# A change to a kernel

A Trainium2 kernel in raw Bass. Each change is traced through the code before it is run; then its result is given, and at the end why.

## The inputs

From the reference program:

~~~python
D_MODEL = 1024
BATCH = 1
SEQ = 1024
DEPTH = 1
N_BRANCHES = 4
BRANCH_WIDTH = D_MODEL // 4
RMS_EPS = 1e-6
CONV_WIDTH = 4
GLA_HEADS = 4
GLA_DV = BRANCH_WIDTH // GLA_HEADS
GLA_DK = GLA_DV // 2
GLA_RANK = 16
GLA_GATE_NORM = 16.0
GLA_CHUNK = 64
GLA_QK_W = GLA_HEADS * GLA_DK
GLA_V_W = GLA_HEADS * GLA_DV
LRU_WIDTH = BRANCH_WIDTH
LRU_BLOCKS = 4
LRU_C = 8.0
DIFF_HEADS = 4
DIFF_DV = BRANCH_WIDTH // DIFF_HEADS
DIFF_DH = DIFF_DV // 2
DIFF_QK_W = DIFF_HEADS * 2 * DIFF_DH
DIFF_V_W = DIFF_HEADS * DIFF_DV
Q_BLOCK = 128
GDN_HEADS = 4
GDN_DK = BRANCH_WIDTH // GDN_HEADS
GDN_DV = BRANCH_WIDTH // GDN_HEADS
GDN_CHUNK = 64
GDN_QK_W = GDN_HEADS * GDN_DK
GDN_V_W = GDN_HEADS * GDN_DV
IN_SPLITS = (GLA_QK_W, GLA_QK_W, GLA_V_W, GLA_V_W, 2 * GLA_RANK,
             LRU_WIDTH, LRU_WIDTH,
             DIFF_QK_W, DIFF_QK_W, DIFF_V_W,
             2 * GDN_QK_W + GDN_V_W, GDN_V_W, 4 * GDN_HEADS)
D_IN = sum(IN_SPLITS)
MEM_LEN = 256
XATTN_HEADS = 4
TOP_K = 2
~~~

The reference program's inputs, by name, type and shape:

~~~text
x: float32 [1, 1024, 1024]
mem: float32 [1, 256, 1024]
mix_norm: float32 [1, 1024]
w_in: float32 [1, 1024, 3120]
gla_lr_up: float32 [1, 2, 16, 128]
gla_lr_bias: float32 [1, 2, 128]
gla_norm: float32 [1, 64]
lru_conv_w: float32 [1, 4, 256]
lru_conv_b: float32 [1, 256]
lru_w_a: float32 [1, 2, 4, 64, 64]
lru_b_a: float32 [1, 2, 256]
lru_w_x: float32 [1, 2, 4, 64, 64]
lru_b_x: float32 [1, 2, 256]
lru_lambda: float32 [1, 2, 256]
diff_lq1: float32 [1, 32]
diff_lk1: float32 [1, 32]
diff_lq2: float32 [1, 32]
diff_lk2: float32 [1, 32]
diff_norm: float32 [1, 64]
gdn_conv_w: float32 [1, 4, 768]
gdn_a_log: float32 [1, 2, 4]
gdn_dt_bias: float32 [1, 2, 4]
gdn_norm: float32 [1, 64]
merge_w: float32 [1, 4, 1024, 1024]
merge_b: float32 [1, 4, 1024]
branch_up: float32 [1, 4, 256, 1024]
mix_out: float32 [1, 1024, 1024]
xattn_norm: float32 [1, 1024]
mem_norm: float32 [1, 1024]
xattn_wq: float32 [1, 1024, 1024]
xattn_wkv: float32 [1, 1024, 2048]
xattn_wo: float32 [1, 1024, 1024]
moe_norm: float32 [1, 1024]
moe_w_group: float32 [1, 1024, 4]
moe_b_group: float32 [1, 4]
moe_w_expert: float32 [1, 1024, 32]
moe_b_expert: float32 [1, 32]
moe_w1: float32 [1, 32, 1024, 512]
moe_w3: float32 [1, 32, 1024, 512]
moe_w2: float32 [1, 32, 512, 1024]
final_norm: float32 [1024]
~~~

## The kernel

This version passes the check below. Parts that the changes do not touch are left out, as marked.

~~~python
import math
from contextlib import ExitStack
import concourse.bass as bass
from concourse import mybir
P = 128
T = 1024
D = 1024
KT = D // P
TT = T // P
NH = 4
WS = 256.0
GSCALE = 1 / 16
# ... lines 13 to 19 stand in the diff
NG = 4
GE = NE // NG
DE = D // 2
KE = DE // P
# ... lines 24 to 44 left out
C_LBA = 44
C_LBX = 48
# ... lines 47 to 58 left out
    def mark(self, *key):
        self.n += 1
        assert key not in self.found, (self.name, key)
        self.found[key] = self.n
        return self.sem, 1
    def at(self, *key):
        if self.known is None:
            return self.sem, 1
        return self.sem, self.known[self.name][key]
    def last(self):
        return self.sem, self.n
def plan_panels(A):
# ... lines 71 to 73 left out
    def add(name, parts, groups):
        nk = max(k0 + s.shape[1] for s, k0, c0 in parts)
        panels.append(dict(name=name, parts=parts, nk=nk, groups=groups))
# ... lines 77 to 79 left out
    def tm(name):
        return [(name, tp) for tp in range(TT // 2)]
    def proj(name, col, groups):
        add(name, [(w_in[:, :, col:col + 256], 0, 0)], groups)
    def merge(i):
        mw = kview(A["merge_w"][i])
# ... lines 86 to 92 stand in the diff
            if (i, q) == (3, 0):
                add("late3", [(up[:, :, 128 * j:128 * j + 256], j - EARLY[0], 0) for j in EARLY[::2]],
                    [("up", 3, j, half) for j in EARLY for half in range(2)])
    def early(*qs):
        for q in qs:
            add(f"early{q}", [(kview(A["merge_w"][3])[:, :, q * 256:q * 256 + 256], 0, 0)],
                [("gate", 3, 2 * q + jt, half) for jt in range(2) for half in range(2)])
# ... lines 100 to 104 left out
    proj("gv", GV, tm("gv"))
    merge(1)
    proj("gog", GOG, tm("gog"))
    proj("dq", DQ, fm("dq", DQ))
    proj("dk", DK, fm("dk", DK))
    proj("dv", DV, tm("dv"))
    merge(0)
    proj("nq", NQKV, fm("nq", 0))
    proj("nk", NQKV + 256, fm("nk", 0))
# ... lines 114 to 130 left out
def plan_schedule(panels):
    order = []
    at = [0]
# ... lines 134 to 136 left out
    def dense(*names, between=()):
        parts = []
        for n in names:
            i = index[n]
            assert i == at[0], (n, panels[at[0]]["name"])
            at[0] += 1
            groups = panels[i]["groups"]
            total = sum(parts_of(k) for k in groups)
            chunks = panels[i + 1]["nk"] // 2 if i + 1 < len(panels) else 0
            made = p = 0
            for g, kind in enumerate(groups):
                for part in range(parts_of(kind)):
                    steps = []
                    while made < chunks and made * total * 3 <= p * chunks * 4:
                        steps.append(("conv", i + 1, made))
                        made += 1
                    steps.append(("mm", i, g, part))
                    p += 1
                    if part == parts_of(kind) - 1:
                        steps.append(("evac", i, g))
                    steps.extend(("merged_pair", tile, h) for tile, h in PAIRS_AT.get(kind[1:] + (part,) if kind[0] == "gate" else None, []))
                    parts.append(steps)
            parts[-1].extend(("conv", i + 1, j) for j in range(made, chunks))
        for step in between:
            if step is not None:
                order.append(step)
            elif parts:
                order.extend(parts.pop(0))
        for steps in parts:
            order.extend(steps)
    merge = lambda i: [f"merge{i}{q}" for q in range(4)] if i != 3 else ["merge30", "late3"] + [f"merge3{q}" for q in LATE[1:]]
# ... lines 168 to 175 left out
    dense("glr_nba", "gqk", "gv", between=lru)
# ... lines 177 to 183 left out
    dense(*merge(1), between=gla)
    dense("gog", "dq", "dk", "dv", between=[("fin", "gla")] + [None] * 16 + [("fin_gate", "gla")] + [None] * 6 + [("fin_tr", "gla")]
# ... lines 186 to 192 left out
            diff += [("diff_stack", u // TT + 1)]
        diff += [None] + [("diff_comb", u + 1)] * more + [("diff_pv", u)] + [None] * (u % 2)
    dense(*merge(0), between=diff)
    gdn = [("fin", "diff")] + [None] * 8 + [("gdn_scal",)] + [None] * 2 + [("fin_tr", "diff")] + [None] * 2 + [("gdn_gam",)] + [None] * 2 + [("gdn_rows",)] + [None] * 2
# ... lines 197 to 208 stand in the diff
        gdn += inv(0, p) + [None] * (2 + (p < 8)) + [("gdn_load", p - 5)] * (p < 7)
    gdn += [("gdn_back", 0)] + [None] * 6 + [("gdn_load_inv", 0), ("gdn_load_inv", 1), ("gdn_read", 1)] + [None] * 7
# ... lines 211 to 226 stand in the diff
    late += [None] * (64 - late.count(None)) + [("norm_stats", "x1", TT), None, ("norm_rows", "x1"), None]
    for tt in range(TT):
        late += [("norm_tile", "x1", tt)] + [None] * 3
    late += [None] * (64 + 32 + 18 - late.count(None))
# ... lines 231 to 234 left out
    dense(*[f"mix{q}" for q in range(4)], *[f"wk{q}" for q in range(4)], *[f"wv{q}" for q in range(4)],
          *[f"wq{q}" for q in range(4)], between=late)
    order.append(("experts_first",))
# ... lines 238 to 241 left out
    dense(*[f"wo{q}" for q in range(4)], between=first)
    order.extend([("x2_gain", 6), ("x2_ss", 1), ("x2_tile", 6), ("x2_tile", 7), ("x2_gain", 7), ("x2_stats", 1), ("x2_last",)])
    return order
def build(nc, A, out, known):
# ... lines 246 to 255 left out
    kind_of = [k for p in panels for k in p["groups"]]
    with ExitStack() as ctx:
        def sem(name):
            return ctx.enter_context(nc.semaphore(name))
        def counter(name):
            if name not in counters:
                counters[name] = Counter(sem(name), name, known)
            return counters[name]
        SB = ctx.enter_context(nc.sbuf_tensor("arena", [P, 52992], F32))
        PS = ctx.enter_context(nc.psum_tensor("psum", [P, 8, 512], F32))
        def f32(off, *shape):
            n = 1
            for s in shape:
                n *= s
            v = SB[:, off:off + n]
            if len(shape) == 2:
                v = v.rearrange("p (a b) -> p a b", b=shape[1])
            if len(shape) == 3:
                v = v.rearrange("p (a b c) -> p a b c", b=shape[1], c=shape[2])
            return v
# ... lines 276 to 285 left out
        at = [0]
# ... lines 287 to 303 left out
        SG_OFF = take(2048)
        SG = [f32(SG_OFF + 512 * s, 512) for s in range(4)]
        gain_row = f32(SG_OFF, D)
        BR = take(0)
# ... lines 308 to 324 left out
        half_b = scol(32)
# ... lines 326 to 382 left out
        UN = BR + 11776
        LQ_OFF = (UN, YP_OFF + 2048)
        LQ = [f32(o, 2048) for o in LQ_OFF]
        NLT = [[f32(o + 1024 * d, NH, P) for d in range(2)] for o in LQ_OFF]
# ... lines 387 to 393 stand in the diff
        GDIAG = [f32(UN + 5120 + 1024 * b, 32, 32) for b in range(2)]
        XZC = [f32(BR + 10752 + 512 * s, 16, 32) for s in range(2)]
        INV_OFF = (BR + 8192, BR + 2048)
        NU = [f32(o, 32, 32) for o in INV_OFF]
        NUT = [f32(o + 1024, 32, 32) for o in INV_OFF]
        RAW = [SB[:, o:o + 2056].rearrange("p (a b) -> p a b", b=1028) for o in (UN, BR + 8184)]
# ... lines 400 to 406 stand in the diff
        n_beta = scol(64)
        n_la = scol(64)
        n_t = [scol(64) for _ in range(4)]
# ... lines 410 to 415 left out
        GAS = n_gas.rearrange("p (d c h) -> p d c h", d=2, c=TT)
# ... lines 417 to 422 left out
        FIN = {
            "gla": dict(o=GO, gate=GOGT, tmp=GTMP, row=R_GLAN, scale=1.0, times=1.0, y=1),
            "diff": dict(o=DO, gate=None, tmp=DTMP, row=R_DIFFN, scale=0.8 / PSCALE, times=PSCALE, y=0),
            "gdn": dict(o=NO, gate=NZT, tmp=NTMP, row=R_GDNN, scale=1.0, times=1.0, y=1),
# ... lines 427 to 528 left out
        by_pool = [i for i, p in enumerate(panels) if p["name"] in ("lx", "lg", "merge01", "merge02", "merge03", "nq")]
        pool_chunks = [c for i in by_pool for c in range(chunk0[i], chunk0[i] + panels[i]["nk"] // 2)]
        def lo_of(c):
            return (pool_lo if c in pool_chunks else vec_lo).at(c)
        def emptied(g):
            kind = kind_of[g]
# ... lines 535 to 537 left out
        late = [n for n, k in enumerate(kind_of) if k[:2] == ("up", 3) and k[2] in EARLY]
        def bank_of(n):
            return PS[:, 2 + late.index(n) % 6 if n in late else n % 2, :]
        def bank_user(n):
            if n in late:
                return late[late.index(n) - 6] if late.index(n) >= 6 else -1
# ... lines 544 to 550 stand in the diff
        def added(n):
            return counter("pool_merge" if kind_of[n][1] == 0 else "vec_merge").at(n)
        def gate_of(n):
            return g_of[("gate",) + kind_of[n][1:]]
        def up_of(n):
            return g_of[("up",) + kind_of[n][1:]]
        early = [n for n in gates if kind_of[n][1] == 3 and kind_of[n][2] in EARLY]
        def early_gate(kind):
            return f32(BR + 4096 * kind[3] + 512 * kind[2], 512)
# ... lines 560 to 570 left out
        rows_out = sem("gdn_rows_out")
        gam_in = [sem(f"gdn_gam_in{s}") for s in range(2)]
# ... lines 573 to 575 left out
        inv_out = [sem(f"gdn_inv_out{b}") for b in range(2)]
# ... lines 577 to 613 left out
        def make_hi(e, m, half):
# ... lines 615 to 620 left out
            nc.scalar.activation(half_of(pieces(e, m)[0], half), half_of(XLAND[m], half), ACT.Copy, scale=WS).then_inc(w_hi[m], 1)
# ... lines 622 to 633 left out
        def _(pe):
            for step in schedule:
                what = step[0]
                if what == "mm":
# ... lines 638 to 641 left out
                    bank = bank_of(n)
                    kind = kind_of[n]
                    if part == 0 and kind[0] == "up":
                        pe.wait_ge(*counter("vec_fin").at("y", kind[1]))
# ... lines 646 to 668 left out
                elif what == "norm_tile":
# ... lines 670 to 674 left out
                    elif which == "mem":
                        pe.wait_ge(*counter("vec_fin").at("y", 3))
# ... lines 677 to 684 left out
                elif what == "lru_dir":
# ... lines 686 to 694 left out
                    for gate in range(2):
# ... lines 696 to 698 left out
                        mm.then_inc(*q.mark("gate", d, t, gate))
# ... lines 700 to 744 left out
                elif what == "gla_o":
# ... lines 746 to 749 left out
                    bank = PS[:, 7, 0:256]
                    if i:
                        pe.wait_ge(*(v if d else a).at("o", d, i - 1))
                    pe.wait_ge(*v.at("state", d, i))
# ... lines 754 to 843 left out
                    nc.tensor.transpose(PS[0:64, 6, 256:384], n_gas, ident).then_inc(*counter("pe_gdn").mark("rows"))
# ... lines 845 to 872 left out
                elif what == "gdn_c":
# ... lines 874 to 876 left out
                    for d in range(2):
# ... lines 878 to 920 left out
                        elif part == 5:
# ... lines 922 to 927 left out
                            if i:
                                pe.wait_ge(*v.at("state", i - 1, d))
# ... lines 930 to 1057 left out
            def product(bank, left, right, m, e, columns, done):
# ... lines 1059 to 1065 left out
                mm.then_inc(done, 1)
# ... lines 1067 to 1097 left out
            pe.wait_ge(*v.at("gates"))
            beyond(pe, block_beyond)
        @block.sync
        def _(sp):
            for step in schedule:
                if step[0] == "norm_stats" and step[1] == "x":
# ... lines 1104 to 1108 left out
                    sp.dma_start(rows, A["rows"].partition_broadcast(P)).then_inc(par_in, 16)
# ... lines 1110 to 1121 left out
                elif step[0] == "diff_stack":
                    h = step[1]
                    if h == 0:
                        sp.wait_ge(*counter("vec_evac").at(g_of["dk", 1, 1]))
                        sp.wait_ge(*counter("vec_fin").at("y", 0))
# ... lines 1127 to 1129 left out
                    for m in range(2):
                        rows_of = slice(64 * (h % 2) + 32 * m, 64 * (h % 2) + 32 * m + 32)
                        for j in range(4):
                            to = slice(32 * j, 32 * j + 32)
# ... lines 1134 to 1140 stand in the diff
                        sp.dma_start(early_gate(kind_of[n]), A["early_gates"][m]).then_inc(gate_in, 16)
                elif step[0] == "x_again":
                    tt = step[1]
                    if tt == 0:
                        sp.wait_ge(*counter("pe_fin").at("tr", "gdn", 1))
                        sp.wait_ge(*counter("vec_fin").at("y", 3))
                    sp.dma_start(X[:, tt, :], A["x"][tt * P:tt * P + P, :]).then_inc(x_again, 16)
                elif step[0] == "mem_again":
# ... lines 1149 to 1165 left out
            sp.dma_start(gain_row, A["gains"][4].partition_broadcast(P)).then_inc(gain_in, 16)
            def load(e, m, done):
                for half in range(2):
                    sp.wait_ge(w_lo[m], 2 * done - 1 + half)
# ... lines 1170 to 1182 left out
            sp.wait_ge(*counter("vec_route").at("gates"))
# ... lines 1184 to 1197 left out
        def _(act):
            S = nc.scalar
            for step in schedule:
                what = step[0]
                if what == "conv":
# ... lines 1203 to 1208 left out
                    S.activation(W[i % 2][0][:, 2 * j:2 * j + 2, 0:wide], LAND[c % NLAND][:, :, 0:wide],
                                 ACT.Copy, scale=WS).then_inc(*act_hi.mark(c))
                elif what == "evac":
                    i, g = step[1:]
                    n = gid[i, g]
                    kind = kind_of[n]
                    name = kind[0]
                    bank = bank_of(n)
# ... lines 1217 to 1223 stand in the diff
                        elif gate_no[n] >= 2:
                            act.wait_ge(*counter("vec_evac").at(up_of(gates[gate_no[n] - 2])))
                        if n == g_of["gate", 1, 0, 0]:
                            act.wait_ge(par_in, 16 * N_PAR)
                            S.activation(half_b, cols[:, C_MERGEB:C_MERGEB + 32], ACT.Copy, scale=0.5).then_inc(*counter("act_bias").mark("half"))
                            act.wait_ge(*counter("act_bias").at("half"))
                        S.activation(SG[gate_no[n] % 2], bank, ACT.Tanh, scale=0.5 / WS,
                                     bias=half_b[:, 8 * kind[1] + kind[2]:8 * kind[1] + kind[2] + 1]).then_inc(*e.mark(n))
                        if n in early:
                            act.wait_ge(*e.at(n))
                            S.dma_start(A["early_gates"][early.index(n)], SG[slot]).then_inc(gate_out[slot], 16)
                    elif name in ("wk", "wv", "wq"):
# ... lines 1236 to 1239 left out
                        if name == "wq":
                            dst = XQ[0][:, kind[1], kind[2] * 512:kind[2] * 512 + 512]
                            src = bank
                        else:
                            src = bank.rearrange("p (a b) -> p a b", a=2)
                            q = kind[1]
                            dst = XK[0][:, 2 * q:2 * q + 2, :] if name == "wk" else XV[0][:, :, q * 256:q * 256 + 256]
                        S.activation(dst, src, ACT.Copy, scale=1 / WS).then_inc(*e.mark(n))
# ... lines 1248 to 1258 left out
                    elif name != "up":
# ... lines 1260 to 1266 left out
                        elif name in ("lx", "nq", "nk", "nv"):
                            base = LXP if name == "lx" else RAW_OF[name]
                            dst, src = base[:, kind[1], 2 + kind[2] * 512:2 + kind[2] * 512 + 512], bank
                        else:
                            base = {"lg": LG_, "gqk": GQK, "dq": DQT[0], "dk": DKT[0]}[name]
                            dst, src = base[:, kind[1], kind[2] * 512:kind[2] * 512 + 512], bank
                        if name == "lx" and g == 2:
                            act.wait_ge(*counter("pe_norm").at("x", "tr", TT - 1))
                        if g == 0:
# ... lines 1276 to 1281 left out
                            elif name == "nq":
                                act.wait_ge(*counter("pe_diff").at("tr", NH * TT - 1, 1))
                            elif name == "nk":
                                act.wait_ge(*counter("pe_fin").at("tr", "diff", 1))
                                act.wait_ge(*counter("vec_fin").at("y", 2))
# ... lines 1287 to 1294 stand in the diff
                    a = counter("act_norm")
                    act.wait_ge(*counter("pe_norm").at("x2", "tr", tt))
                    if tt >= 2:
                        act.wait_ge(*counter("pe_route").at("logits", tt - 2))
# ... lines 1299 to 1301 left out
                elif what == "x2_stats":
# ... lines 1303 to 1306 left out
                    S.activation(norm_r[:, tiles], norm_ss[:, tiles], ACT.Ln, scale=1 / D, bias=eps_col).then_inc(*a.mark("x2", n, "ln"))
                    act.wait_ge(*a.last())
                    S.activation(norm_r[:, tiles], norm_r[:, tiles], ACT.Exp, scale=-0.5).then_inc(*a.mark("x2", n, "r"))
                elif what == "router_prep":
                    act.wait_ge(*counter("vec_norm").at("x1", "xh", TT - 1))
                    S.dma_start(gain_row, A["gains"][GAINS.index("x2")].partition_broadcast(P)).then_inc(gain_in, 16)
                    act.wait_ge(*counter("vec_route").at("router_gain"))
                    S.activation(WRP[0], WR, ACT.Copy, scale=WS).then_inc(*counter("act_route").mark("router_w"))
                elif what == "norm_stats":
                    which, n = step[1:]
                    a = counter("act_norm")
                    if which == "x" and n == 0:
                        S.preload_act_table_set(LN_EXP)
                        for tt in range(0, TT, 2):
                            S.dma_start(X[:, tt, :], A["x"][tt * P:tt * P + P, :]).then_inc(x_in[tt], 16)
                            if tt == 2:
                                S.dma_start(gain_row, A["gains"][0].partition_broadcast(P)).then_inc(gain_in, 16)
# ... lines 1324 to 1340 left out
                    S.activation(norm_r[:, tiles], norm_ss[:, tiles], ACT.Ln, scale=1 / D, bias=eps_col).then_inc(*a.mark(*key, "ln"))
                    act.wait_ge(*a.last())
                    S.activation(norm_r[:, tiles], norm_r[:, tiles], ACT.Exp, scale=-0.5).then_inc(*a.mark(*key, "r"))
# ... lines 1344 to 1356 left out
                elif what == "norm_tile":
# ... lines 1358 to 1367 left out
                    if which == "mem" and tt == 1:
                        act.wait_ge(*counter("vec_norm").at("mem", "xh", 1))
                        S.dma_start(gain_row, A["gains"][GAINS.index("x1")].partition_broadcast(P)).then_inc(gain_in, 16)
                elif what == "lru_pre":
# ... lines 1372 to 1374 left out
                    S.activation(l_e, l_t, ACT.Exp).then_inc(*a.mark("e"))
                elif what == "lru_dir":
# ... lines 1377 to 1379 left out
                    act.wait_ge(*q.at("gate", d, t, 0))
# ... lines 1381 to 1384 left out
                    S.activation(LR_, PS[:, 2:4, :].rearrange("p a b -> p (a b)"), ACT.Sigmoid,
                                 bias=cols[:, C_LBA + k:C_LBA + k + 1]).then_inc(*a.mark("r", d, t))
                    act.wait_ge(*q.at("gate", d, t, 1))
                    S.activation(LI_, PS[:, 4:6, :].rearrange("p a b -> p (a b)"), ACT.Sigmoid,
                                 bias=cols[:, C_LBX + k:C_LBX + k + 1]).then_inc(*a.mark("i", d, t))
                    act.wait_ge(*v.at("coef"))
                    act.wait_ge(*a.last())
                    S.activation(LA_, LR_, ACT.Exp, scale=l_nc[:, k:k + 1]).then_inc(*a.mark("a", d, t))
                    S.activation(LTH, LR_, ACT.Tanh, scale=l_pc[:, k:k + 1]).then_inc(*a.mark("th", d, t))
# ... lines 1394 to 1402 left out
                elif what == "gla_sp":
# ... lines 1404 to 1409 left out
                    S.activation(TB, TB, ACT.Exp, scale=-1.0).then_inc(*a.mark("exp", d))
                    act.wait_ge(*a.last())
                    S.activation(TB, TB, ACT.Ln, bias=1.0).then_inc(*a.mark("ln", d))
                elif what == "gla_exp":
# ... lines 1414 to 1416 left out
                    S.activation(g_em, g_mid, ACT.Exp, scale=-1 / 16).then_inc(*a.mark("em", d))
                    S.activation(g_ee, g_end, ACT.Exp, scale=-1 / 16).then_inc(*a.mark("ee", d))
                    S.activation(TC, TA, ACT.Exp, scale=1 / 16).then_inc(*a.mark("e2", d))
                    S.activation(TB, TA, ACT.Exp, scale=-1 / 16).then_inc(*a.mark("e1", d))
# ... lines 1421 to 1434 left out
                elif what == "fin":
# ... lines 1436 to 1440 left out
                    if br == "gdn":
                        act.wait_ge(*counter("act_gdn").at("o", 3, 1))
                        act.wait_ge(*counter("vec_gdn").at("o", TT - 1, 1))
                        act.wait_ge(*counter("vec_gdn").at("state", TT - 1, 1))
# ... lines 1445 to 1450 left out
                    S.activation(fin_r, fin_ss, ACT.Ln, scale=1 / 64 / f["times"] ** 2, bias=eps_col).then_inc(*a.mark("ln", br))
                    act.wait_ge(*a.last())
                    S.activation(fin_r, fin_r, ACT.Exp, scale=-0.5).then_inc(*a.mark("r", br))
                elif what == "fin_gate":
# ... lines 1455 to 1457 left out
                    if f["gate"] is not None:
                        act.wait_ge(*counter("act_evac").at(g_of[{"gla": "gog", "gdn": "nz"}[br], 3]))
                        S.activation(f["gate"], f["gate"], ACT.Silu).then_inc(*a.mark("silu", br))
                elif what == "fin_tr":
# ... lines 1462 to 1464 left out
                    if br != "gla":
                        act.wait_ge(*pe_mm.at(g_of["up", {"diff": 1, "gdn": 0}[br], KT - 1, 1]))
# ... lines 1467 to 1470 left out
                elif what == "diff_pre":
# ... lines 1472 to 1475 left out
                    S.activation(d_lam[:, 0:2], d_lam[:, 0:2], ACT.Exp).then_inc(*a.mark("lam"))
                elif what == "diff_exp":
# ... lines 1478 to 1481 left out
                    for m in range(2):
                        act.wait_ge(*v.at("max", u, m))
                        S.activation(DS[u % 2][:, m, :], DS[u % 2][:, m, :], ACT.Exp, scale=-1.0,
                                     bias=d_mx[u % 2][:, m:m + 1], accum_out=d_l[u % 2][:, m:m + 1])\
# ... lines 1486 to 1501 left out
                elif what == "gdn_silu":
# ... lines 1503 to 1505 left out
                    act.wait_ge(*v.at("conv", s, 1))
                    S.activation(dst, dst, ACT.Silu).then_inc(*a.mark("silu", s))
                    if s != "nv":
                        act.wait_ge(*a.last())
                        if s == "nk":
                            act.wait_ge(*v.at("norm", "nq"))
                        S.activation(NSQ, dst, ACT.Square).then_inc(*a.mark("sq", s))
                        S.preload_act_table_set(LN_EXP)
                elif what == "gdn_ss":
                    s = step[1]
                    a, v, q = counter("act_gdnp"), counter("vec_gdnp"), counter("pe_gdn")
                    if s != "nv":
                        for j in range(4):
# ... lines 1519 to 1521 left out
                            S.activation(NSQ[:, j // 2, (j % 2) * 512:(j % 2) * 512 + 512], PS[:, 2 + j, :], ACT.Ln,
                                         bias=eps_col).then_inc(*a.mark("ln", s, j))
                        act.wait_ge(*a.last())
                        S.activation(NSQ, NSQ, ACT.Exp, scale=-0.5, bias=lneighth if s == "nq" else 0.0).then_inc(*a.mark("rn", s))
                elif what == "gdn_tm":
                    s = step[1]
                    a, v, q = counter("act_gdnp"), counter("vec_gdnp"), counter("pe_gdn")
                    if s != "nq":
                        for j in range(4):
                            act.wait_ge(*q.at("tm", s, j))
                            S.activation((NKT if s == "nk" else NVP[0])[:, 2 * j:2 * j + 2, :],
                                         PS[:, 2 + j, :].rearrange("p (c n) -> p c n", c=2), ACT.Copy).then_inc(*a.mark("tm", s, j))
                elif what == "gdn_scal":
                    a, v = counter("act_gdnp"), counter("vec_gdnp")
# ... lines 1536 to 1540 left out
                    S.activation(n_t[1], n_t[1], ACT.Exp).then_inc(*a.mark("e"))
                    S.activation(n_al, rows[:, R_ALOG:R_ALOG + 8], ACT.Exp).then_inc(*a.mark("al"))
                elif what == "gdn_gam":
                    a, v = counter("act_gdnp"), counter("vec_gdnp")
                    act.wait_ge(*counter("pe_gdn").at("gam"))
                    S.activation(n_eg, PS[:, 6, 0:192], ACT.Exp).then_inc(*a.mark("eg"))
                elif what == "gdn_rows":
                    a = counter("act_gdnp")
                    act.wait_ge(*counter("pe_gdn").at("rows"))
                    S.activation(GROWS[:, 0, :], PS[0:64, 6, 256:384], ACT.Copy).then_inc(*a.mark("rows"))
# ... lines 1551 to 1580 stand in the diff
                            for b in range(4):
                                bp = slice(32 * b, 32 * b + 32)
                                src = NLT[i % 2][1][bp] if d else PS[bp, 3, :].rearrange("p (h n) -> p h n", h=NH)
                                S.activation(GDIAG[i // 4][bp, 8 * (i % 4) + 4 * d:8 * (i % 4) + 4 * d + 4, :], src[:, :, bp], ACT.Copy)                                    .then_inc(*a.mark("diag", i, d, b))
                elif what == "gdn_c":
                    i, part = step[1:]
                    a, v, q = (counter(f"{e}_gdn") for e in ("act", "vec", "pe"))
                    for d in range(2):
                        c = i if d == 0 else TT - 1 - i
                        if part == 0:
# ... lines 1591 to 1594 left out
                            for u in range(2):
                                r0 = 32 * d + 4 * c + 2 * u
                                S.dma_start(NQD[d][64 * u:64 * u + 64], A["gdn_rows"][1, r0:r0 + 2].partition_broadcast(64)).then_inc(eg_in, 16)
                        elif part in (2, 3):
# ... lines 1599 to 1603 left out
                            else:
# ... lines 1605 to 1608 left out
                                S.activation(NZP[d][0], NZ_[d], ACT.Copy, scale=WS).then_inc(*a.mark("zh", i, d))
# ... lines 1610 to 1616 left out
                        elif part == 6 and i < 4:
                            act.wait_ge(*q.at("o", i, d))
                            S.activation(NO[:, c, :], PS[:, 2 + 3 * d, 0:256], ACT.Copy, scale=1 / WS).then_inc(*a.mark("o", i, d))
                    if part == 4:
                        for d in range(2):
                            S.activation(NQP[i % 2][d][0], NQT[i % 2][d], ACT.Copy, scale=WS).then_inc(*a.mark("qh", i, d))
                elif what == "gdn_out":
                    i = step[1]
                    act.wait_ge(*counter("vec_gdn").at("qt", i, 1))
# ... lines 1626 to 1630 left out
                elif what == "gdn_read":
                    b = step[1]
                    act.wait_ge(diag_out[b], 16)
                    if b:
                        for u in range(2):
                            act.wait_ge(*counter("pe_gdn").at("qk", TT - 1, 1, u))
                    S.dma_start(NU[b].rearrange("p r c -> p (r c)"), A["gdn_diag"][b].rearrange("u (b f) -> (u b) f", b=4)).then_inc(diag_in[b], 16)
                elif what == "gdn_back":
                    b = step[1]
                    act.wait_ge(*counter("vec_gdn").at("inv", b))
                    for n, m in enumerate((NU[b], NUT[b])):
                        S.dma_start(A["gdn_inv"][b, n].rearrange("u (b f) -> (u b) f", b=4), m.rearrange("p r c -> p (r c)")).then_inc(inv_out[b], 16)
# ... lines 1643 to 1653 left out
                elif what == "gdn_load_inv":
                    i = step[1]
                    s = i % 2
                    act.wait_ge(inv_out[i // 4], 32)
                    if i >= 2:
                        act.wait_ge(*counter("pe_gdn").at("o", i - 2, 1))
# ... lines 1660 to 1662 left out
                elif what == "merged_pair":
# ... lines 1664 to 1669 left out
                    S.activation(MP[0][:, k, cs], merged[:, k, cs], ACT.Copy, scale=0.5 / WS).then_inc(*a.mark("merged", k, h))
                    if (k, h) == (KT - 1, 1):
                        act.wait_ge(*counter("vec_evac").at(g_of["up", 3, KT - 1, 1]))
                        S.dma_start(gain_row, A["gains"][1].partition_broadcast(P)).then_inc(gain_in, 16)
# ... lines 1674 to 1710 left out
            S.activation(r_g4, r_g4, ACT.Exp).then_inc(*a.mark("group_exp"))
            act.wait_ge(*v.at("top_diff"))
            S.activation(r_ex, r_x, ACT.Exp).then_inc(*a.mark("top_exp"))
# ... lines 1714 to 1719 left out
            def silu(e):
                act.wait_ge(pe_a1, e + 1)
                after(act, vec_g, e)
                S.activation(SL, PS[:, 2, :], ACT.Silu, scale=1 / WS).then_inc(act_sl, 1)
# ... lines 1724 to 1728 left out
            def y_copy(e, s, n):
                after(act, y_out[s], 16 * n)
                for half in range(2):
                    act.wait_ge(pe_y, 2 * e + 1 + half)
                    S.activation(YB[s][:, half, :], PS[:, 5 + half, :], ACT.Copy, scale=1 / (WS * GSCALE)).then_inc(act_y, 1)
# ... lines 1734 to 1766 left out
            act.wait_ge(*v.at("gates"))
# ... lines 1768 to 1770 left out
            for t0, t1 in BATCHES:
# ... lines 1772 to 1775 left out
                S.activation(f_r[:, t0:t1], f_ss[:, t0:t1], ACT.Ln, scale=1 / D, bias=eps_col).then_inc(*a.mark("ln", t0))
                act.wait_ge(*a.last())
                S.activation(f_r[:, t0:t1], f_r[:, t0:t1], ACT.Exp, scale=-0.5).then_inc(*a.mark("r", t0))
        @block.vector
        def _(dve):
# ... lines 1781 to 1800 left out
            for step in schedule:
                what = step[0]
                if what == "conv" and step[1] in by_pool:
                    continue
                elif what == "conv":
# ... lines 1806 to 1809 left out
                    V.scalar_tensor_tensor(W[i % 2][1][:, 2 * j:2 * j + 2, 0:wide], LAND[c % NLAND][:, :, 0:wide], WS,
                                           W[i % 2][0][:, 2 * j:2 * j + 2, 0:wide], ALU.mult, ALU.subtract)\
                        .then_inc(*vec_lo.mark(c))
                elif what == "evac":
                    i, g = step[1:]
                    n = gid[i, g]
                    kind = kind_of[n]
                    name = kind[0]
                    bank = bank_of(n)
                    e = counter("vec_evac")
# ... lines 1820 to 1828 stand in the diff
                        dve.wait_ge(*pe_mm.at(n))
                        if not first:
                            dst = SG[2 + add_no[n] % 2]
                            if add_no[n] >= 2:
                                dve.wait_ge(*added(adds[add_no[n] - 2]))
                        V.scalar_tensor_tensor(dst, gate, 1.0, bank, ALU.add, ALU.mult).then_inc(*e.mark(n))
# ... lines 1835 to 1840 left out
                    elif name in ("mix", "wo"):
# ... lines 1842 to 1845 left out
                        V.scalar_tensor_tensor(xs, bank.rearrange("p (a b) -> p a b", a=2), 1 / WS, xs, ALU.mult, ALU.add)\
                            .then_inc(*e.mark(n))
                    elif name in ("wk", "wv", "wq", "dq", "dk", "dv"):
# ... lines 1849 to 1863 left out
                        V.scalar_tensor_tensor(lo, src, 1 / WS, hi, ALU.mult, ALU.subtract).then_inc(*e.mark(n))
# ... lines 1865 to 1901 left out
                elif what == "router_prep":
# ... lines 1903 to 1912 left out
                    V.scalar_tensor_tensor(WRP[1], WR, WS, WRP[0], ALU.mult, ALU.subtract).then_inc(*v.mark("router_w"))
# ... lines 1914 to 1963 left out
                    V.tensor_tensor(l_s, l_s, l_q, ALU.add).then_inc(*v.mark("sp"))
# ... lines 1965 to 1995 left out
                elif what == "lru_fin":
# ... lines 1997 to 2001 left out
                    V.tensor_tensor(Y[0][1], LHS, Y[0][0], ALU.subtract).then_inc(*counter("vec_fin").mark("y", 1))
# ... lines 2003 to 2010 left out
                elif what == "gla_scan":
# ... lines 2012 to 2015 left out
                    V.scalar_tensor_tensor(TA, TA, 0.0, TB, ALU.max, ALU.add).then_inc(*v.mark("sp", d))
# ... lines 2017 to 2026 left out
                    mid, end = (63, 127) if d == 0 else (64, 0)
                    V.tensor_copy(g_mid, sums[:, :, mid]).then_inc(*v.mark("mid", d))
                    V.tensor_copy(g_end, sums[:, :, end]).then_inc(*v.mark("end", d))
                    dve.wait_ge(*v.at("mid", d))
# ... lines 2031 to 2085 left out
                        V.scalar_tensor_tensor(o3, o3, f["scale"], bc(gain.unsqueeze(1), P, 32, 64), ALU.mult, ALU.mult)\
# ... lines 2087 to 2186 left out
                        V.tensor_tensor(dst, dst, NSQ, ALU.mult).then_inc(*v.mark("norm", s))
# ... lines 2188 to 2202 left out
                    V.scalar_tensor_tensor(n_t[0], n_t[0], 0.0, n_la, ALU.max, ALU.add).then_inc(*v.mark("sp"))
# ... lines 2204 to 2429 left out
            def gates():
# ... lines 2431 to 2465 left out
                then(V.tensor_copy(IDX[:, NE:NBLK], PS[:, 7, 300:300 + NOV]), "gates")
# ... lines 2467 to 2723 left out
        for gate, name in enumerate(("lru_w_a", "lru_w_x")):
# ... lines 2725 to 2733 left out
def kernel(**inputs):
# ... lines 2735 to 2744 left out
    def program(known):
        nc = _bacc.Bacc("TRN2", target_bir_lowering=False, num_devices=1)
        A = {n[3:-5]: nc.dram_tensor(n, v.shape, mybir.dt.from_np(v.dtype), kind="ExternalInput").ap()
             for n, v in arrays.items()}
        out = nc.dram_tensor("out_0_dram", (1, T, D), F32, kind="ExternalOutput").ap()
        A["gdn_lq"] = nc.dram_tensor("gdn_lq", (TT, P, 2048), F32, kind="Internal").ap()
        A["early_gates"] = nc.dram_tensor("early_gates", (2 * len(EARLY), P, 512), F32, kind="Internal").ap()
        A["gdn_rows"] = nc.dram_tensor("gdn_rows", (2, 64, P), F32, kind="Internal").ap()
        A["gdn_diag"] = nc.dram_tensor("gdn_diag", (2, 32, 4096), F32, kind="Internal").ap()
        A["gdn_inv"] = nc.dram_tensor("gdn_inv", (2, 2, 32, 4096), F32, kind="Internal").ap()
        A["xhat"] = nc.dram_tensor("xhat", (T, D), F32, kind="Internal").ap()
        A["yrows"] = nc.dram_tensor("yrows", (NBLK * P, D), F32, kind="Internal").ap()
# ... lines 2757 to 2760 left out
~~~

## The check

Each version is built for the chip and then run in the instruction-level simulator with its race detector on. The run must end, and the outputs must be finite and agree with the reference within bounds. A version can fail by a data race, a semaphore race, a deadlock, NaN or inf, wrong values, a read of memory that it has not written, or a refusal by the build. The simulator fills memory that was never written with NaN and refuses most reads of bytes that still belong to an earlier tile.

## Change 1, to the kernel above

~~~diff
--- before.py
+++ after.py
@@ -13,7 +13,7 @@
 NLAND = 4
 EARLY = (2, 3, 4, 5)
 LATE = (0, 3)
-PAIRS_AT = {(3, 1, 0, 2): [(0, 2)], (3, 6, 0, 1): [(1, 2)], (3, 6, 0, 3): [(2, 2)], (3, 6, 1, 1): [(3, 2)], (3, 6, 1, 3): [(4, 2)],
+PAIRS_AT = {(3, 6, 0, 0): [(0, 2)], (3, 6, 0, 1): [(1, 2)], (3, 6, 0, 3): [(2, 2)], (3, 6, 1, 1): [(3, 2)], (3, 6, 1, 3): [(4, 2)],
             (3, 7, 0, 1): [(5, 2)], (3, 7, 0, 3): [(6, 2)], (3, 7, 1, 2): [(7, 0)]}
 PSCALE = 16.0
 NE = 32
@@ -86,7 +86,9 @@
         up = kview(A["branch_up"][i])
         for q in range(4) if i != 3 else LATE:
             pairs = [[(kind, i, 2 * q + jt, half) for half in range(2)] for jt in range(2) for kind in ("gate", "up")]
-            if (i, q) != (3, 0):
+            if (i, q) == (3, 0):
+                pairs = pairs[::2] + pairs[1::2]
+            else:
                 pairs = [[pairs[2 * jt][half], pairs[2 * jt + 1][half]] for jt in range(2) for half in range(2)]
             add(f"merge{i}{q}", [(mw[:, :, q * 256:q * 256 + 256], 0, 0), (up[:, :, q * 256:q * 256 + 256], KT, 0)],
                 [kind for pair in pairs for kind in pair])
@@ -197,12 +199,12 @@
     gdn += [("gdn_conv", "nq")] + [None] * 8 + [("gdn_silu", "nq")] + [None] * 3 + [("gdn_ss", "nq")] + [None] * 5
     gdn += [("gdn_conv", "nk"), ("gdn_norm", "nq")] + [None] * 8 + [("gdn_silu", "nk")] + [None] * 3 + [("gdn_ss", "nk")] + [None] * 5
     gdn += [("gdn_norm", "nk"), ("gdn_conv", "nv"), None, ("gdn_tm", "nk")] + [None] * 7
-    gdn += [("gdn_silu", "nv")] + [None] * 2 + [("gdn_tm", "nv"), None]
+    gdn += [("gdn_silu", "nv"), ("gdn_first",)] + [None] * 2 + [("gdn_tm", "nv"), None]
     inv = lambda b, p: [("gdn_inv", b, 3 * p + 1, 3 * p + 4)]
     gdn += [("gdn_a", 0, 0), None, None]
     for i in range(TT):
         mid = {6: inv(0, 2)}.get(i, [])
-        gdn += [("gdn_a", i, 1)] + {6: inv(0, 1), 7: inv(0, 4)}.get(i, []) + [None] + [("gdn_a", i + 1, 0), None] * (i + 1 < TT) + mid
+        gdn += [("gdn_a", i, 1)] + {6: inv(0, 1), 7: inv(0, 4)}.get(i, []) + [None] * (1 + (i < 6)) + [("gdn_a", i + 1, 0), None] * (i + 1 < TT) + mid
         gdn += [("gdn_a", i, 2), ("gdn_out", i)] + [("gdn_ship", 0)] * (i == 3) + [None] * (1 + (i > 0))
         gdn += {4: [("gdn_read", 0), None], 5: inv(0, 0) + [None], 6: inv(0, 3) + [None], 7: [("gdn_ship", 1)]}.get(i, [])
     for p in range(5, 10):
@@ -211,16 +213,15 @@
     for i in range(TT):
         for part in range(7):
             gdn += [("gdn_back", 1)] * ((i, part) == (3, 1))
-            gdn += [("gdn_c", i, part)] + [None] * (1 <= part < 6)
+            gdn += [("gdn_c", i, part)] + [None] * (part < 6 + (i < 2))
             if i < 3 and part in (1, 2, 4) or (i, part) == (0, 5):
                 gdn += inv(1, 3 * i + (i > 0) + (1, 2, 4, 5).index(part))
             if part == 2 and i and i + 1 < TT:
                 gdn += [("gdn_load", i + 1), ("gdn_load_inv", i + 1)]
-    dense("nq", "nk", "nv", *merge(2), *[f"early{q}" for q in (1, 2)], between=gdn)
-    dense("nz", between=[("fin", "gdn")])
-    order += [("fin_gate", "gdn"), ("early_in",)]
+    dense("nq", "nk", "nv", *merge(2), *[f"early{q}" for q in (1, 2)], "nz", between=gdn)
     again = [x for tt in range(TT) for x in (None, ("x_again", tt))]
-    dense(*merge(3), between=[None] * 4 + [("fin_tr", "gdn"), ("mem_again",)] + [None] * 16 + [("mem_stats",)] + again)
+    dense(*merge(3), between=[("fin", "gdn"), ("fin_gate", "gdn"), ("early_in",)] + [None] * 11 + [("fin_tr", "gdn"), ("mem_again",)]
+          + [None] * 12 + [("mem_stats",)] + again)
     order.append(("merged_pair", KT - 1, 1))
     late = [None] * 3 + [("norm_stats", "mem", 2)] + [None] * 2 + [("norm_rows", "mem")] + [None] * 3 + [("norm_tile", "mem", 0)]
     late += [None] * 4 + [("norm_tile", "mem", 1)]
@@ -387,7 +388,7 @@
         NQT = [[f32(o + 1024 * d + 512, NH, P) for d in range(2)] for o in LQ_OFF]
         NX, NY, NZ_ = ([f32(UN + 2048 + 1536 * d + 512 * j, NH, P) for d in range(2)] for j in range(3))
         NKE, NKD, NWK, NQD, NVN = ([f32(UN + 5120 + 1280 * d + 256 * j, 2, P) for d in range(2)] for j in range(5))
-        NGR = (NX, NZ_)
+        NGR = [[f32(BR + 8192 + 1024 * j + 512 * d, NH, P) for d in range(2)] if j < 2 else (NX, NZ_)[j % 2] for j in range(TT)]
         NZP = [(f16(UN + 2560 + 1536 * d, NH, P), f16(UN + 2816 + 1536 * d, NH, P)) for d in range(2)]
         NQP = [[(f16(o + 1024 * d, NH, P), f16(o + 1024 * d + 256, NH, P)) for d in range(2)] for o in LQ_OFF]
         NNP = [(f16(UN + 5632 + 1280 * d, 2, P), f16(UN + 5760 + 1280 * d, 2, P)) for d in range(2)]
@@ -400,7 +401,7 @@
         RAW_OF = {"nq": RAW[0], "nk": RAW[1], "nv": RAW[0]}
         NVF = f32(UN + 2056, 2, T)
         NSQ = f32(UN + 4104, 2, T)
-        NZT = f32(UN, TT, 256)
+        NZT = f32(BR + 2048, TT, 256)
         NTMP = f32(UN + 2048, TT, 256)
         assert UN + 7680 <= 52992, UN
         NBA_ = scol(128)
@@ -544,7 +545,8 @@
             return max([m for m in range(n) if m not in late and (n - m) % 2 == 0], default=-1)
         block = ctx.enter_context(nc.Block())
         g_of = {k: n for n, k in enumerate(kind_of)}
-        gates = [n for n, k in enumerate(kind_of) if k[0] == "gate"]
+        kept = [n for n, k in enumerate(kind_of) if k[0] == "gate" and k[1] == 3 and k[2] < EARLY[0]]
+        gates = [n for n, k in enumerate(kind_of) if k[0] == "gate" and n not in kept]
         adds = [n for n, k in enumerate(kind_of) if k[0] == "up" and k[1] != 1]
         gate_no = {n: m for m, n in enumerate(gates)}
         add_no = {n: m for m, n in enumerate(adds)}
@@ -1134,7 +1136,7 @@
                             sp.dma_start(KSTACK[h % 2][to, m, :], DKT[j % 2][rows_of, h // 2, :]).then_inc(stack_in[h], 16)
                             sp.dma_start(QSTACK[h % 2][to, m, :], DQT[j // 2][rows_of, h // 2, :]).then_inc(stack_in[h], 16)
                 elif step[0] == "early_in":
-                    sp.wait_ge(*counter("vec_fin").at("g", "gdn"))
+                    sp.wait_ge(*counter("vec_fin").at("done", "gdn"))
                     for s in range(2):
                         sp.wait_ge(gate_out[s], 16 * len(early) // 2)
                     for m, n in enumerate(early):
@@ -1217,7 +1219,12 @@
                     e = counter("act_evac")
                     if name not in ("mix", "wo"):
                         act.wait_ge(*pe_mm.at(n))
-                    if name == "gate":
+                    if n in kept:
+                        if n == kept[0]:
+                            act.wait_ge(*counter("vec_gdn").at("state", TT - 1, 1))
+                        S.activation(early_gate(kind), bank, ACT.Tanh, scale=0.5 / WS,
+                                     bias=half_b[:, 8 * kind[1] + kind[2]:8 * kind[1] + kind[2] + 1]).then_inc(*e.mark(n))
+                    elif name == "gate":
                         slot = gate_no[n] % 2
                         if gate_no[n] >= 2 and gates[gate_no[n] - 2] in early:
                             act.wait_ge(gate_out[slot], 16 * sum(m < n and gate_no[m] % 2 == slot for m in early))
@@ -1287,8 +1294,7 @@
                             elif name == "nv":
                                 act.wait_ge(*counter("vec_gdnp").at("conv", "nq", 1))
                             elif name == "nz":
-                                act.wait_ge(*counter("pe_gdn").at("o", TT - 1, 1))
-                                act.wait_ge(*counter("vec_gdn").at("state", TT - 1, 1))
+                                act.wait_ge(inv_out[1], 32)
                         S.activation(dst, src, ACT.Copy, scale=1 / WS).then_inc(*e.mark(n))
                 elif what == "x2_tile":
                     tt = step[1]
@@ -1551,30 +1557,33 @@
                     S.activation(GROWS[:, 1, :], PS[0:64, 6, 256:384], ACT.Exp).then_inc(*a.mark("egrows"))
                     act.wait_ge(*a.at("egrows"))
                     S.dma_start(A["gdn_rows"].rearrange("k r n -> r k n"), GROWS).then_inc(rows_out, 16)
+                elif what == "gdn_first":
+                    act.wait_ge(*counter("vec_gdnp").at("conv", "nk", 1))
+                    act.wait_ge(rows_out, 16)
+                    for j in range(2):
+                        for d in range(2):
+                            r0 = 32 * d + 4 * (j if d == 0 else TT - 1 - j)
+                            S.dma_start(NGR[j][d], A["gdn_rows"][0, r0:r0 + 4].partition_broadcast(P)).then_inc(gam_in[j], 16)
                 elif what == "gdn_a":
                     i, part = step[1:]
                     a, v, q, po = (counter(f"{e}_gdn") for e in ("act", "vec", "pe", "pool"))
                     if part == 0:
-                        for j in ((0, 1) if i == 0 else (i + 1,) if i + 1 < TT else ()):
-                            if j == 0:
-                                act.wait_ge(*counter("vec_gdnp").at("norm", "nk"))
-                                act.wait_ge(*counter("act_gdnp").at("tm", "nv", 3))
-                                act.wait_ge(rows_out, 16)
-                            for d in range(2):
-                                if j >= 2:
-                                    act.wait_ge(*a.at("dt", j - 2, d))
-                                r0 = 32 * d + 4 * (j if d == 0 else TT - 1 - j)
-                                S.dma_start(NGR[j % 2][d], A["gdn_rows"][0, r0:r0 + 4].partition_broadcast(P)).then_inc(gam_in[j % 2], 16)
                         for d in range(2):
                             c = i if d == 0 else TT - 1 - i
                             act.wait_ge(gam_in[i % 2], 32 * (i // 2) + 32)
                             for h in range(NH):
-                                S.activation(NGR[i % 2][d][:, h, :], NGR[i % 2][d][:, h, :], ACT.Relu, scale=-1.0, bias=GAS[:, d, c, h:h + 1])\
+                                S.activation(NGR[i][d][:, h, :], NGR[i][d][:, h, :], ACT.Relu, scale=-1.0, bias=GAS[:, d, c, h:h + 1])\
                                     .then_inc(*a.mark("low", i, d, h))
                             act.wait_ge(*a.last())
                             if i:
                                 act.wait_ge(*po.at("dts", i - 1, d))
-                            S.activation(NY[d], NGR[i % 2][d], ACT.Exp, scale=-1.0).then_inc(*a.mark("dt", i, d))
+                            S.activation(NY[d], NGR[i][d], ACT.Exp, scale=-1.0).then_inc(*a.mark("dt", i, d))
+                        j = i + 2
+                        for d in range(2):
+                            if j < TT:
+                                act.wait_ge(*(a.at("dt", j - 2, d) if j >= 4 else counter("act_gdnp").at("tm", "nv", 3)))
+                                r0 = 32 * d + 4 * (j if d == 0 else TT - 1 - j)
+                                S.dma_start(NGR[j][d], A["gdn_rows"][0, r0:r0 + 4].partition_broadcast(P)).then_inc(gam_in[j % 2], 16)
                     elif part == 2:
                         for d in range(2):
                             act.wait_ge(*(v.at("lt", i, 1) if d else q.at("l0", i)))
@@ -1820,9 +1829,8 @@
                     if name == "up":
                         first = kind[1] == 1
                         dst = merged[:, kind[2], kind[3] * 512:kind[3] * 512 + 512]
-                        gate = SG[gate_no[gate_of(n)] % 2]
+                        gate = early_gate(kind) if gate_of(n) in early + kept else SG[gate_no[gate_of(n)] % 2]
                         if gate_of(n) in early:
-                            gate = early_gate(kind)
                             dve.wait_ge(gate_in, 16 * len(early))
                         else:
                             dve.wait_ge(*counter("act_evac").at(gate_of(n)))
~~~

### Trace

1. Hunks in order.
- `PAIRS_AT`: pair (0,2) moves to gate (3,6,0) part 0.
- merge30 groups become four gates, then four ups.
- Schedule: new `gdn_first`; extra `None`s; `nz` joins the long `dense`; `fin`, `fin_gate`, `early_in` and `fin_tr` of gdn move inside merge(3).
- `NGR` becomes eight entries, the first two at BR+8192..10239.
- `NZT` moves from UN to BR+2048..4095.
- `kept` gates leave `gates` and so the `SG` numbering.
- `early_in` waits on "done", not "g".
- The kept gate evacuation writes `early_gate(kind)`.
- The `nz` evacuation waits on `inv_out[1]`, not on pe "o" and vec "state".
- `gdn_a` part 0 loads j = i+2, after the exp.
- The up evacuation reads `early_gate` for kept gates.

2. Merge order. `pairs` is [gate jt0, up jt0, gate jt1, up jt1]; `pairs[::2] + pairs[1::2]` gives both gates, then both ups, with two halves each. Does pair (0,2) come too early? The ups of tile 0 are all in merge30, before late3 and merge33, and the pair is emitted in merge33 at gate (3,6,0). It follows its producers in the schedule, so no cycle arises.

3. `SG` numbering. Gates of branches 1, 0 and 2 number 48, so the eight early gates take 48..55 and the merge33 gates start at 56. Gate 56 has `gates[54]` in early and waits for `gate_out[0]` at 16*4 = 64; gate 57 waits for 64 on slot 1; gate 58 waits for vec_evac of the up of gate 56. The kept gates never touch `SG`, so removing them drops no guard. `early_in` still waits for 64 per slot. Closed.

4. Kept gate storage. Tiles 0 and 1 give BR+0..1023 (half 0) and BR+4096..5119 (half 1). The early loads take BR+1024..3071 and BR+5120..7167, which is disjoint. The up evacuation indexes with the up's kind, whose tile and half equal the gate's, and falls to `dve.wait_ge(*counter("act_evac").at(gate_of(n)))`. The write `.then_inc(*e.mark(n))` is on act_evac. The read is ordered.

5. Does a kept gate overwrite live gdn data? On the scalar queue, `fin` gdn comes before the first part of merge30 and waits for vec "o" 7,1, vec "state" 7,1 and act "o" 3,1. The kept evacuation repeats the state wait. The remaining danger is `NO`, which `fin` keeps using. Its address is left out. It is 2048 words; one overlapping the kept slots as one contiguous range would nearly always reach the early-load ranges too, which the passing code filled with only "g" behind them. This is support, not proof; the printed lines show no clash.

6. `NZT` at BR+2048..4095 equals `NU[1]` and `NUT[1]` exactly. The last printed use of those is `gdn_back` 1, two DMAs of 16 each, and the first nz evacuation waits for `inv_out[1]` at 32. A full count of each DMA means that its reads are over. Could the scalar queue reach nz before it issues `gdn_back` 1? Taking a gate or projection as four parts and an up as one: nq, nk, nv 48, merge2 80, early 32, nz 16, in all 176.
`None`s: 16 at the front, 16+16+8+3 gives 59; +2; the `gdn_a` loop 4+25+4+3+3 = 39 gives 100; 13 gives 113; 13 gives 126; `gdn_c` 14+36 = 50 gives 176. The part sizes are inferred, yet the totals agree. nz parts are the last sixteen, in `gdn_c` i = 5..7, while `gdn_back` 1 is at i = 3 part 1. No deadlock.

7. `early_in` loads BR+1024..3071, which overlaps `NZT` at 2048..3071. Can it land before the gate product reads `NZT`? The wait is now vec_fin "done"; the old "g" would not obviously cover a gate read. The marking line is left out; the name and the change fit the final product. Vector work for it needs "silu", which needs act_evac nz 3, finished in the preceding `dense`. No cycle with the sync queue is seen.

8. Waits removed from nz: pe "o" 7,1 and vec "state" 7,1. They guarded the UN area, which nz no longer writes. `fin` may write `NTMP` at UN+2048; its own wait on vec "o" 7,1 follows pe "o" 7,1, because the vector engine evacuates i ≥ 4. The guard remains transitively.

9. `gdn_first` writes BR+8192..10239, where `RAW[1]` ended (BR+8184..10239). It waits for `conv nk 1` and for `rows_out` 16. It is issued after `gdn_silu nv`, so both producers precede it. Counts: gam_in[0] 32 for j=0, 64 for j=2, 128 for j=6; gam_in[1] the same for odd j. At i=0 the wait is 32, and only then is j=2 issued; at i=2 it is 64; at i=7 it is 128. No DMA pairs of different j on one semaphore are in flight together. Loads end at j=7, issued at i=5.

10. Reuse of entries. j=2 goes to `NX`, j=3 to `NZ_`, both after act_gdnp "tm nv 3". The removed `norm nk` wait: `NZ_[1]` at UN+4608 lies in `NSQ`. Norm nk precedes conv nv on the vector engine, which the Trainium skill's PSUM page calls a strict FIFO queue, and `gdn_silu nv` waits for vec_gdnp "conv nv 1", a later count. Ordered. j=4 waits for dt 2, j=7 for dt 5, both just issued before it. The last trips i=6 and 7 skip loading.

11. `NY` is written at i=0 without the old block. It overlaps `NVF` and `NSQ`. Earlier on the same queue `gdn_tm nv` waited for all four marks of the PE transposes, so `NVF` is read out. Closed.

12. `gdn_read` 0 refills BR+8192.. at i=4. It waits for `diag_out[0]`, shipped after the i=3 diagonals on the scalar engine, after dt 0 and dt 1. The new `NGR` use is over.

13. merge30 ups need y 3 from `fin_tr` gdn. It is placed after 11 parts, while the ups begin after 16 gate parts. The bank rule for n-2 alternates as before and act_evac is marked for kept gates. `fin_tr` also needs ups of branch 0, long done.

14. The riskiest access is the `early_in` load over `NZT`, closed by the "done" wait; next is `nz` over `NU[1]`, closed by `act.wait_ge(inv_out[1], 32)`. Hidden addresses and the hidden mark leave some risk of a race, but no printed line yields a failure. The forecast is a pass.

Verdict before the run: it passes the check (chance of passing: 83 in 100).

### Result

The version passed the check. It also gave the right result on a Trainium2 chip.

## Why change 1 passed

A near version failed with a semaphore race:

~~~text
SemaphoreRace: Activation (I-13469) waits for semaphore $132 gdn_gam_in0 >= 32, which can be met by Activation (I-13446) (incremented it to 16), Activation (I-13447) (incremented it to 32) and also by Activation (I-13465) (incremented it to 48), Activation (I-13467) (incremented it to 64): on hardware the wait may pass after either.
~~~

From that version to this one:

~~~diff
--- before.py
+++ after.py
@@ -1569,13 +1569,4 @@
                     a, v, q, po = (counter(f"{e}_gdn") for e in ("act", "vec", "pe", "pool"))
                     if part == 0:
-                        j = i + 2
-                        for d in range(2):
-                            if j < TT:
-                                if j >= 4:
-                                    act.wait_ge(*a.at("dt", j - 2, d))
-                                else:
-                                    act.wait_ge(*counter("act_gdnp").at("tm", "nv", 3))
-                                r0 = 32 * d + 4 * (j if d == 0 else TT - 1 - j)
-                                S.dma_start(NGR[j][d], A["gdn_rows"][0, r0:r0 + 4].partition_broadcast(P)).then_inc(gam_in[j % 2], 16)
                         for d in range(2):
                             c = i if d == 0 else TT - 1 - i
@@ -1588,4 +1579,10 @@
                                 act.wait_ge(*po.at("dts", i - 1, d))
                             S.activation(NY[d], NGR[i][d], ACT.Exp, scale=-1.0).then_inc(*a.mark("dt", i, d))
+                        j = i + 2
+                        for d in range(2):
+                            if j < TT:
+                                act.wait_ge(*(a.at("dt", j - 2, d) if j >= 4 else counter("act_gdnp").at("tm", "nv", 3)))
+                                r0 = 32 * d + 4 * (j if d == 0 else TT - 1 - j)
+                                S.dma_start(NGR[j][d], A["gdn_rows"][0, r0:r0 + 4].partition_broadcast(P)).then_inc(gam_in[j % 2], 16)
                     elif part == 2:
                         for d in range(2):
~~~

The easiest place to break was the sharing of `gam_in[j % 2]` by loads j and j+2.

In this version `gdn_first` issues j = 0 and 1. `gdn_a` 0 part 0 then runs `act.wait_ge(gam_in[i % 2], 32 * (i // 2) + 32)`, which is 32. Only after that wait does it issue j = 2 on the same semaphore. Each later trip waits for load i before it issues load i + 2, so no wait on the semaphore can be met by a later load. At i = 7 the wait is 128 and nothing more is issued.

The near version ran the `j = i + 2` block before the wait. The message fits: I-13446 and I-13447 take `gdn_gam_in0` to 16 and 32 (likely j = 0, d = 0 and 1), I-13465 and I-13467 to 48 and 64 (likely j = 2). All were issued before the wait at I-13469. The `tm nv 3` wait in front of j = 2 says nothing about j = 0 having landed.

The rule stands in the message and in the Trainium skill's DMA page: two DMAs in flight on one semaphore can fill each other's count, since up to 16 engines finish independently. `NGR[0]` could then be read stale. The near version on a chip: not run.

The trace in hindsight. Step 9 decided it: "At i=0 the wait is 32, and only then is j=2 issued", with 64 at i = 2 and 128 at i = 7. That is the order the near version lacked. One detail of step 1 is false: `fin_tr` of gdn does not move inside merge(3), since the old line `dense(*merge(3), between=[None] * 4 + [("fin_tr", "gdn"), ...` already held it there; it only moves later, from after 4 parts to after 11. Nothing later in the trace rests on that. The recount in step 6 stands: 176 parts against 176 `None`s, with `nz` in the last sixteen. Its part sizes were inferred.

Step 5 rested on the unprinted address of `NO`, step 7 on the unprinted line that marks "done", step 8 on unprinted `gdn_c` lines. The pass shows no race there on the simulated schedule and the chip result was right. The exact address and marking line stay unprinted.

To carry over. When a prefetch is moved or deepened and its DMAs share a semaphore by parity, check that the next load on that semaphore is issued only after the wait for the earlier load is passed, or after the earlier load is otherwise known to have landed; a wait that only frees the destination does not do this.
